# A change to a kernel

A Trainium2 kernel in Tile for eight cores. Each change is traced through the code before it is run; then its result is given, and at the end why.

## The inputs

From the reference program:

~~~python
D_MODEL = 1024
BATCH = 1
SEQ = 256
DEPTH = 2
D_MIX = D_MODEL
N_MIXERS = 4
D_GROUP = D_MIX // N_MIXERS
HEADS_PER_MIXER = 4
HEAD_DIM = D_GROUP // HEADS_PER_MIXER
POOL_WINDOWS = (2, 4, 8, 16)
CONV_WIDTH = 3
CHUNK = 128
D_FF = 2816
D_IN = D_GROUP * 7
SPLITS = tuple(D_GROUP * i for i in (1, 2, 3, 4, 5, 6))
ALPHA = (2 * DEPTH) ** 0.25
BETA = (8 * DEPTH) ** -0.25
LN_EPS = 1e-5
kernel_name = "hybrid_headgroup_fourier_pool_conv_gmlp_encoder"
_drawn_inputs = setup_float32
def setup_float32(seed: int = 0) -> dict:
    key = jax.random.key(0)
    ks = jax.random.split(key, 24)
    L = DEPTH
    def nrm(k, shape, scale):
        return jax.random.normal(k, shape, jnp.float32) * scale
    return {
        "x": nrm(ks[0], (BATCH, SEQ, D_MODEL), 1.0),
        "ffn1_w_gate": nrm(ks[1], (L, D_MODEL, D_FF), D_MODEL ** -0.5),
        "ffn1_w_up": nrm(ks[2], (L, D_MODEL, D_FF), D_MODEL ** -0.5),
        "ffn1_w_down": nrm(ks[3], (L, D_FF, D_MODEL), BETA * D_FF ** -0.5),
        "ln1_g": 1.0 + nrm(ks[4], (L, D_MODEL), 0.05),
        "ln1_b": nrm(ks[5], (L, D_MODEL), 0.02),
        "mix_w_in": nrm(ks[6], (L, D_MODEL, D_IN), D_MODEL ** -0.5),
        "pool_w": nrm(ks[7], (L, HEADS_PER_MIXER, HEAD_DIM, HEAD_DIM), HEAD_DIM ** -0.5),
        "pool_scale": 1.0 + nrm(ks[8], (L, D_GROUP), 0.1),
        "conv_w": nrm(ks[9], (L, CONV_WIDTH, D_GROUP), CONV_WIDTH ** -0.5),
        "gmlp_ln_g": 1.0 + nrm(ks[10], (L, D_GROUP), 0.05),
        "gmlp_ln_b": nrm(ks[11], (L, D_GROUP), 0.02),
        "gmlp_w_s": nrm(ks[12], (L, HEADS_PER_MIXER, CHUNK, CHUNK), CHUNK ** -0.5),
        "gmlp_b_s": 1.0 + nrm(ks[13], (L, HEADS_PER_MIXER, CHUNK), 0.02),
        "mix_w_out": nrm(ks[14], (L, D_MIX, D_MODEL), BETA * D_MIX ** -0.5),
        "ln2_g": 1.0 + nrm(ks[15], (L, D_MODEL), 0.05),
        "ln2_b": nrm(ks[16], (L, D_MODEL), 0.02),
        "ffn2_w_gate": nrm(ks[17], (L, D_MODEL, D_FF), D_MODEL ** -0.5),
        "ffn2_w_up": nrm(ks[18], (L, D_MODEL, D_FF), D_MODEL ** -0.5),
        "ffn2_w_down": nrm(ks[19], (L, D_FF, D_MODEL), BETA * D_FF ** -0.5),
        "ln3_g": 1.0 + nrm(ks[20], (L, D_MODEL), 0.05),
        "ln3_b": nrm(ks[21], (L, D_MODEL), 0.02),
    }
def setup_float32(seed=0):
    import zlib
    import numpy as np
    out = dict(_drawn_inputs(seed))
    spreads = {}
    factors = {'pool_scale': 10.966, 'gmlp_ln_g': 17.499, 'gmlp_ln_b': 43.366, 'gmlp_b_s': 22.001}
    for name, (base, spread) in spreads.items():
        noise = np.random.default_rng([zlib.crc32(name.encode()), seed]).standard_normal(out[name].shape)
        drawn = base * np.exp(spread * noise) if base else spread * noise
        out[name] = __import__('jax').numpy.asarray(drawn.astype(out[name].dtype))
    for name, factor in factors.items():
        out[name] = (out[name] * factor).astype(out[name].dtype)
    return out
def setup_inputs():
    return {k: jnp.asarray(v).astype(jnp.bfloat16) for k, v in setup_float32(0).items()}
~~~

## The kernel

This version passes the check below.

~~~python
import numpy as np
import ml_dtypes
from concourse import mybir
import concourse.bass as bass
BF = mybir.dt.bfloat16
F32 = mybir.dt.float32
AF = mybir.ActivationFunctionType
ALU = mybir.AluOpType
ENG = mybir.EngineType
DEPTH = 2
D = 1024
FF = 352
FT = ((0, 128), (128, 128), (256, 96))
ALPHA = (2 * DEPTH) ** 0.25
EPS = 1e-5
GROUP = [list(range(8))]
NB = 6
def input_shard_spec():
    ax = ("core_a", "core_b", "hbm")
    return {
        "ffn1_w_gate": (None, None, ax),
        "ffn1_w_up": (None, None, ax),
        "ffn1_w_down": (None, ax, None),
        "ffn2_w_gate": (None, None, ax),
        "ffn2_w_up": (None, None, ax),
        "ffn2_w_down": (None, ax, None),
    }
def _tables():
    bf = ml_dtypes.bfloat16
    s = np.arange(256)
    ang = 2 * np.pi * ((s[:, None] * s[None, :]) % 256) / 256
    dft_seq = np.concatenate([np.cos(ang) / 16, -np.sin(ang) / 16], axis=1).astype(bf)
    j = np.arange(64)
    a2 = 2 * np.pi * ((j[:, None] * j[None, :]) % 64) / 64
    cd, sd = np.cos(a2) / 8, np.sin(a2) / 8
    dft_head = np.stack(
        [np.concatenate([cd[:, 32 * q:32 * q + 32], sd[:, 32 * q:32 * q + 32]], axis=1) for q in range(2)]
    ).astype(bf)
    bands = []
    t = np.arange(256)
    for w in (2, 4, 8, 16):
        lo = np.clip(t - w // 2, 0, 256)
        hi = np.clip(t + w - w // 2, 0, 256)
        m = ((s[:, None] >= lo[None, :]) & (s[:, None] < hi[None, :])) / (hi - lo)[None, :]
        bands.append(m - np.eye(256))
    own = np.zeros((8, 96, 12))
    for r in range(8):
        for j in range(3):
            for l in range(DEPTH):
                for q in range(2):
                    own[r, (2 * j + q) * 16 + l * 8 + r, 4 * j + 2 * l + q] = 1
    return dft_seq, dft_head, np.stack(bands).astype(bf), own.astype(bf)
def kernel(tc, ins, outs):
    nc = tc.nc
    V, A, G, PE, SP = nc.vector, nc.scalar, nc.gpsimd, nc.tensor, nc.sync
    dft_seq_np, dft_head_np, bands_np, own_sel_np = _tables()
    dft_seq = nc.inline_tensor(dft_seq_np, name="dft_seq")
    dft_head = nc.inline_tensor(dft_head_np, name="dft_head")
    bands = nc.inline_tensor(bands_np, name="bands")
    own_sel = nc.inline_tensor(own_sel_np, name="own_sel")
    identb_d = nc.inline_tensor(np.eye(128).astype(ml_dtypes.bfloat16), name="ident_b")
    pid = nc.sync.partition_id()
    grp = pid // 2
    par = pid % 2
    gpid = nc.gpsimd.partition_id()
    ggrp = gpid // 2
    gpar = gpid % 2
    x_in, out = ins["x"], outs[0]
    LNS = ("ln1", "ln2", "ln3")
    with tc.sbuf_pool(name="w", bufs=1) as wp, tc.sbuf_pool(name="xb", bufs=1) as xp, \
            tc.sbuf_pool(name="tmp", bufs=2) as tp, tc.psum_pool(name="ps", bufs=1) as pp:
        def T(shape, dt, name):
            return wp.tile(shape, dt, name=name)
        def psum(shape, dt, tag, bufs, name):
            return pp.tile(shape, dt, tag=tag, bufs=bufs, name=name)
        def gu_bank(shape, name):
            return psum(shape, F32, "gu", 3, name)
        def misc_bank(shape, name, dt=F32):
            return psum(shape, dt, "misc", 3, name)
        state = {"anchor": None}
        def load(dst, src):
            ins_ = SP.dma_start(out=dst, in_=src)
            if state["anchor"] is not None:
                tc.add_manual_dep(
                    ins_.ins, state["anchor"].ins.name,
                    mybir.DependencyInfo(mybir.DependencyClass.Sync, mybir.DependencyReason.DATA), reason="pace")
            return ins_
        identb = T([128, 128], BF, "identb")
        xn = T([128, 2, D], BF, "xn")
        xo = T([128, 2, 128], BF, "xo")
        A.dma_start(out=identb[:], in_=identb_d[:, :])
        SP.dma_start(out=xn[:, 0, :], in_=x_in[0, 0:128, :])
        SP.dma_start(out=xn[:, 1, :], in_=x_in[0, 128:256, :])
        wgf = [T([128, 8 * FF + 32], BF, f"wg{i}") for i in range(4)]
        wg = [t[:, 0:8 * FF].rearrange("p (k f) -> p k f", k=8) for t in wgf]
        wuf = [T([128, 8 * FF + 32], BF, f"wu{i}") for i in range(4)]
        wu = [t[:, 0:8 * FF].rearrange("p (k f) -> p k f", k=8) for t in wuf]
        wd = [T([128, 3, D], BF, f"wd{i}") for i in range(4)]
        def ffn_loads(i):
            l, nm = i // 2, ("ffn1", "ffn2")[i % 2]
            g = ins[nm + "_w_gate"][l].rearrange("(k p) f -> p k f", p=128)
            u = ins[nm + "_w_up"][l].rearrange("(k p) f -> p k f", p=128)
            dn = ins[nm + "_w_down"][l]
            r = []
            for k in range(0, 8, 2):
                r.append(lambda k=k: load(wg[i][:, k:k + 2, :], g[:, k:k + 2, :]))
                r.append(lambda k=k: load(wu[i][:, k:k + 2, :], u[:, k:k + 2, :]))
            r.append(lambda: load(wd[i][:, 0, :], dn[0:128, :]))
            r.append(lambda: load(wd[i][:, 1, :], dn[128:256, :]))
            r.append(lambda: load(wd[i][0:96, 2, :], dn[256:352, :]))
            return r
        wap = [T([128, 8, 128], BF, f"wap{l}") for l in range(DEPTH)]
        wn = [T([128, 8, 384], BF, f"wn{l}") for l in range(DEPTH)]
        wt = [T([128, 8, 128], BF, f"wt{l}") for l in range(DEPTH)]
        wo = [T([128, D], BF, f"wo{l}") for l in range(DEPTH)]
        fold = [T([128, 96], BF, f"fold{l}") for l in range(DEPTH)]
        convd = [T([128, 3, 128], BF, f"convd{l}") for l in range(DEPTH)]
        wst = [T([128, 128], BF, f"wst{l}") for l in range(DEPTH)]
        wsr = T([128, DEPTH, 128], BF, "wsr")
        bse = T([128, DEPTH, 128], BF, "bse")
        cw = T([64, DEPTH, 3], BF, "cw")
        pw = T([128, DEPTH, 32], BF, "pw")
        psc = T([128, DEPTH, 32], BF, "psc")
        gmg = T([128, DEPTH, 32], BF, "gmg")
        gmb = T([128, DEPTH, 32], BF, "gmb")
        dseq = T([128, 2, 512], BF, "dseq")
        band = T([128, 2, 256], BF, "band")
        lnr = T([96, 128], BF, "lnr")
        ownsel = T([96, 12], BF, "ownsel")
        def mix_loads(l):
            wi = ins["mix_w_in"][l].rearrange("(k p) c -> p k c", p=128)
            wo_d = ins["mix_w_out"][l].rearrange("(m r) d -> m r d", m=4)
            r = []
            r.append(lambda: load(wap[l][:, :, 0:64], wi[:, :, bass.ds(grp * 64, 64)]))
            r.append(lambda: load(wap[l][:, :, 64:128], wi[:, :, bass.ds(grp * 64 + 256, 64)]))
            for q in range(4):
                r.append(lambda q=q: load(wt[l][:, :, 32 * q:32 * q + 32], wi[:, :, bass.ds(pid * 32 + 256 * (q + 2), 32)]))
            r.append(lambda: load(wn[l][:, :, 96:128], wi[:, :, bass.ds(pid * 32 + 1536, 32)]))
            for k in range(0, 8, 4):
                r.append(lambda k=k: load(wn[l][:, k:k + 4, 128:384], wi[:, k:k + 4, 1536:1792]))
            for p, m in enumerate((2, 0, 1, 3)):
                r.append(lambda p=p, m=m: load(wo[l][32 * p:32 * p + 32, :],
                                               wo_d[m:m + 1, bass.ds(pid * 32, 32), :].rearrange("o r d -> (o r) d")))
            return r
        for t in (*wgf, *wuf):
            V.memset(t[:, 8 * FF:8 * FF + 32], 0.0)
        warm = T([128, 512], BF, "warm")
        V.memset(warm[:], 0.0)
        ones_b = T([128, 1], BF, "ones_b")
        V.memset(ones_b[:], 1.0 / D)
        e_bs = T([128, 128], BF, "e_bs")
        V.memset(e_bs[:], 0.0)
        V.memset(e_bs[0:1, 96:128], 1.0)
        mhalf = T([128, 1], F32, "mhalf")
        V.memset(mhalf[:], -0.5)
        epsln = T([128, 1], F32, "epsln")
        V.memset(epsln[:], EPS / ALPHA ** 2)
        lm = [T([128, 128], BF, f"lm{h}") for h in range(2)]
        for h in range(2):
            V.memset(lm[h][:], 0.0)
            V.memset(lm[h][:, 3:4], 1.0)
        qall = [T([128, 416], BF, f"qall{h}") for h in range(2)]
        vn = [T([128, 128], BF, f"vn{h}") for h in range(2)]
        zc = T([128, 258], BF, "zc")
        gbx = T([128, NB - 1, 8, 2], BF, "gbx")
        gbp = [T([128, 8, 128], BF, f"gbp{l}") for l in range(DEPTH)]
        selx = T([96, 6, 128], BF, "selx")
        corrx = T([128, 6, 128], BF, "corrx")
        cct = [T([128, 2, 128], BF, f"cct{t}") for t in range(3)]
        for t in (fold[0], bse):
            G.memset(t[:], 0.0)
        small = []
        for i, nm in enumerate(LNS):
            for j, q in enumerate(("g", "b")):
                small.append((lnr[(2 * i + j) * 16:(2 * i + j) * 16 + 16, :], ins[f"{nm}_{q}"].rearrange("l (k p) -> (l k) p", p=128)))
        small.append((ownsel[:], own_sel[bass.ds(gpid, 1), :, :].rearrange("o r c -> (o r) c")))
        small.append((fold[0][0:64, 0:64], dft_head[bass.ds(gpar, 1), :, :].rearrange("o c j -> (o c) j")))
        small.append((pw[64:128, :, :], ins["pool_w"][:, bass.ds(ggrp, 1), :, bass.ds(gpar * 32, 32)].rearrange("l o c j -> (o c) l j")))
        small.append((psc[64:128, :, :], ins["pool_scale"][None, :, bass.ds(gpid * 32, 32)].to_broadcast([64, DEPTH, 32])))
        small.append((wsr[:], ins["gmlp_w_s"][:, bass.ds(ggrp, 1), :, :].rearrange("l o q k -> (o q) l k")))
        small.append((cw[32:64, :, :], ins["conv_w"][:, :, bass.ds(gpid * 32, 32)].rearrange("l k c -> c l k")))
        small.append((bse[0:1, :, :], ins["gmlp_b_s"][:, bass.ds(ggrp, 1), :].rearrange("l o q -> o l q")))
        small.append((gmg[:], ins["gmlp_ln_g"][None, :, bass.ds(gpid * 32, 32)].to_broadcast([128, DEPTH, 32])))
        small.append((gmb[:], ins["gmlp_ln_b"][None, :, bass.ds(gpid * 32, 32)].to_broadcast([128, DEPTH, 32])))
        for dst, src in small:
            G.dma_start(out=dst, in_=src)
        for t in (fold[1], selx, *cct, *qall, *vn, zc, *convd, *gbp):
            G.memset(t[:], 0.0)
        ml0, ml1 = mix_loads(0), mix_loads(1)
        big = ffn_loads(0) + [lambda: load(xo[:], x_in[0, :, bass.ds(pid * 128, 128)].rearrange("(t p) c -> p t c", p=128))] + ml0[:9]
        for i, f in enumerate(big):
            f()
        queue = [lambda: load(dseq[:], dft_seq[:, :].rearrange("(t p) c -> p t c", p=128)),
                 lambda: load(band[:], bands[bass.ds(grp, 1), :, :].rearrange("o (t p) c -> p (o t) c", p=128))]
        queue += ml0[9:] + ffn_loads(1) + ml1[:2] + ffn_loads(2) + ml1[2:] + ffn_loads(3)
        def pace(anchor, n):
            state["anchor"] = anchor
            for _ in range(n):
                if queue:
                    queue.pop(0)()
        corrg = [T([128, 2, 384], BF, f"corrg{i}") for i in range(2)]
        corrn = [T([128, 384], BF, f"corrn{l}") for l in range(DEPTH)]
        corrt = T([128, 128], BF, "corrt")
        lnown = T([128, 12], F32, "lnown")
        def bufs(shape, dt, nm):
            return [[xp.tile(shape, dt, name=f"{nm}{b}{h}") for h in range(2)] for b in range(NB)]
        def two(shape, dt, nm):
            t = [[xp.tile(shape, dt, name=f"{nm}{b}{h}") for h in range(2)] for b in range(2)]
            return [t[b % 2] for b in range(NB)]
        ysend, yrecv = two([128, 8, 128], BF, "ys"), bufs([128, 8, 128], BF, "yr")
        zsend = two([128, 128], BF, "zs")
        zrecv = bufs([128, 8, 128], BF, "zr")
        ssend, srecv = two([128, 2], F32, "ss"), bufs([128, 8, 2], F32, "sr")
        osend = [xp.tile([128, 128], BF, name=f"os{h}") for h in range(2)]
        shared = [t[:] for g_ in (yrecv, zrecv, srecv) for r in g_ for t in r]
        xt0 = xp.tile([128, 8, 256], BF, name="xt0")
        xres = [[xp.tile([128, 128], BF, name=f"xres{p}{h}") for h in range(2)] for p in range(2)]
        rows = [[xp.tile([128, 128], BF, name=f"rows{p}{h}") for h in range(2)] for p in range(2)]
        rbc = [[xp.tile([128, 128], BF, name=f"rbc{p}{h}") for h in range(2)] for p in range(2)]
        rs = [xp.tile([128, 1], F32, name=f"rs{h}") for h in range(2)]
        rsb = [xp.tile([128, 1], BF, name=f"rsb{h}") for h in range(2)]
        epsv = [xp.tile([128, 1], F32, name=f"epsv{h}") for h in range(2)]
        with tc.collective(replica_groups=GROUP, shared_outs=shared, sems=3 * 2 * NB) as cc, \
                tc.manual_schedule(engines={ENG.PE, ENG.DVE, ENG.Activation, ENG.Pool}):
            sem_i = [0]
            def exchange(dst, src, **kw):
                s = cc.sems[sem_i[0]]
                sem_i[0] += 1
                inc = cc.remote_dma_broadcast_einops(dst, src, remote_sem=s, **kw)
                cc.wait_inc(s, inc, acquire=[dst])
            def all_gather(dst, src):
                exchange(dst, src, repeat="R p f -> S p R f")
            def all_to_all(dst, src):
                exchange(dst, src, rearrange="R p S f -> S p R f")
            def warm_up(n):
                w = misc_bank([128, 512], "wps")
                for i in range(n):
                    PE.matmul(w[:], warm[:, 0:128], warm[:], start=True, stop=True)
            def initial():
                for h in range(2):
                    for kk in range(0, 8, 4):
                        t = misc_bank([128, 4, 128], "tps", BF)
                        for k in range(4):
                            PE.transpose(t[:, k, :], xn[:, h, (kk + k) * 128:(kk + k + 1) * 128], identb[:])
                        if kk:
                            A.activation(xt0[:, kk:kk + 4, 128 * h:128 * h + 128], t[:], AF.Copy)
                        else:
                            V.tensor_copy(xt0[:, kk:kk + 4, 128 * h:128 * h + 128], t[:])
            def prep_own():
                t = misc_bank([128, 2, 128], "tps", BF)
                for h in range(2):
                    PE.transpose(t[:, h, :], xo[:, h, :], identb[:])
                for h in range(2):
                    A.activation(xres[1][h][:], t[:, h, :], AF.Copy)
                o = misc_bank([128, 12], "ops")
                PE.matmul(o[:], lnr[:], ownsel[:], start=True, stop=True)
                V.tensor_copy(lnown[:], o[:])
            def prep_ln():
                t = misc_bank([128, 96], "tps", BF)
                PE.transpose(t[:], lnr[:], identb[0:96, 0:96])
                tv = t[:].rearrange("p (j q l k) -> p j l q k", j=3, q=2, l=DEPTH)
                for b, (j, l) in enumerate(((0, 0), (1, 0), (2, 0), (0, 1), (1, 1))):
                    V.tensor_copy(gbx[:, b].rearrange("p k q -> p q k"), tv[:, j, l])
                for l in range(DEPTH):
                    V.tensor_copy(gbp[l][:, :, 0:2].rearrange("p k q -> p q k"), tv[:, 0, l])
                V.tensor_copy(selx[:, 0:5, 2:4], ownsel[:, 0:10].rearrange("p (a q) -> p a q", q=2))
                V.tensor_copy(selx[:, 5, 0:2], ownsel[:, 10:12])
            def prep_corrx():
                for a0, n in ((0, 4), (4, 2)):
                    t = misc_bank([128, 4, 128], "cps")
                    for a in range(n):
                        PE.matmul(t[:, a, :], selx[:, a0 + a, :], lnr[:], start=True, stop=True)
                    A.activation(corrx[:, a0:a0 + n, :], t[:, 0:n, :], AF.Copy)
            def prep_mix_small(l):
                if l:
                    G.tensor_copy(fold[l][0:64, 0:64], fold[0][0:64, 0:64])
                G.tensor_tensor(fold[l][64:128, 64:96], pw[64:128, l, :], psc[64:128, l, :], ALU.mult)
                cwf = tp.tile([64, 3], F32, name="cwf")
                G.tensor_copy(cwf[32:64, :], cw[32:64, l, :])
                for k in range(3):
                    G.tensor_scalar(convd[l][32:64, k, 0:32], identb[32:64, 32:64], cwf[32:64, k:k + 1], None, ALU.mult)
            def prep_mix_fold(l):
                for kk in range(0, 8, 4):
                    t = misc_bank([128, 4, 128], "tps", BF)
                    for k in range(4):
                        PE.transpose(t[:, k, :], wap[l][:, kk + k, :], identb[:])
                    wapt = tp.tile([128, 4, 128], BF, name="wapt")
                    V.tensor_copy(wapt[:], t[:])
                    f = misc_bank([128, 4, 96], "fps")
                    for k in range(4):
                        PE.matmul(f[:, k, :], wapt[:, k, :], fold[l][:], start=True, stop=True)
                    A.activation(wn[l][:, kk:kk + 4, 0:96], f[:], AF.Copy)
            def prep_mix_ws(l):
                t = misc_bank([128, 128], "tps", BF)
                PE.transpose(t[:], wsr[:, l, :], identb[:])
                A.activation(wst[l][:], t[:], AF.Copy)
            def down_send(b, h, lhs, rhs, nk, scale, groups):
                ys = [psum([128, 4, 128], F32, "y", 2, "yps") for _ in range(2)]
                first = None
                for ks in groups:
                    for q in range(2):
                        for d in range(4):
                            for k in ks:
                                m = PE.matmul(ys[q][:, d, :], lhs(k, 4 * q + d), rhs(k), start=(k == 0 and d == 0), stop=(k == nk - 1 and d == 3))
                                first = first or m
                V.tensor_scalar(ysend[b][h][:, 0:4, :], ys[0][:], scale, None, ALU.mult)
                A.activation(ysend[b][h][:, 4:8, :], ys[1][:], AF.Copy, scale=scale)
                all_to_all(yrecv[b][h][:], ysend[b][h][:])
                return first
            class Red:
                def __init__(self, b, h, j, l, corr_prev, last=False):
                    self.b, self.h, self.j, self.l, self.cp, self.last = b, h, j, l, corr_prev, last
                def sums(self):
                    b, h, p = self.b, self.h, (self.b + 1) % 2
                    z = misc_bank([128, 128], "zps")
                    first = PE.matmul(z[:], identb[:], xres[p][h][:], start=True, stop=False)
                    if self.cp is not None:
                        PE.matmul(z[:], corrx[:, self.cp, :], rows[p][h][:], start=False, stop=False)
                    for r in range(8):
                        PE.matmul(z[:], identb[:], yrecv[b][h][:, r, :], start=False, stop=(r == 7))
                    c = 4 * self.j + 2 * self.l
                    zb = tp.tile([128, 2, 128], BF, name="zb")
                    A.activation(zsend[b][h][:], z[:], AF.Copy, scale=lnown[:, c:c + 1])
                    if not self.last:
                        all_gather(zrecv[b][h][:], zsend[b][h][:])
                    A.activation(zb[:, 0, :], z[:], AF.Copy)
                    A.activation(zb[:, 1, :], z[:], AF.Square)
                    self.zb = zb
                    return first
                def stats(self):
                    b, h = self.b, self.h
                    s = misc_bank([128, 2], "sps")
                    for i in range(2):
                        PE.matmul(s[:, i:i + 1], self.zb[:, i, :], ones_b[:], start=True, stop=True)
                    V.tensor_copy(ssend[b][h][:], s[:])
                    all_gather(srecv[b][h][:], ssend[b][h][:])
                def all(self):
                    self.sums()
                    self.stats()
            def chain(b, h):
                st = tp.tile([128, 2], F32, name="st")
                V.tensor_reduce(st[:], srecv[b][h][:].rearrange("p r s -> p s r"), mybir.AxisListType.X, ALU.add)
                msq = tp.tile([128, 1], F32, name="msq")
                V.scalar_tensor_tensor(msq[:], st[:, 0:1], st[:, 0:1], epsln[:], ALU.mult, ALU.subtract)
                var = tp.tile([128, 1], F32, name="var")
                V.tensor_tensor(var[:], st[:, 1:2], msq[:], ALU.subtract)
                G.tensor_tensor(rs[h][:], var[:], mhalf[:], ALU.pow)
                V.tensor_scalar(lm[h][:, 0:1], st[:, 0:1], -1.0, None, ALU.mult)
                V.tensor_scalar(epsv[h][:], var[:], EPS, None, ALU.mult)
                V.tensor_copy(rsb[h][:], rs[h][:])
                V.tensor_tensor(lm[h][:, 1:2], var[:], rs[h][:], ALU.mult)
                V.scalar_tensor_tensor(lm[h][:, 2:3], st[:, 0:1], -1.0, rs[h][:], ALU.mult, ALU.mult)
            def chain_bc(b, h):
                p = b % 2
                t = misc_bank([128, 128], "bps")
                first = PE.matmul(t[:], rsb[h][:].to_broadcast([128, 128]), identb[:], start=True, stop=True)
                V.tensor_copy(rbc[p][h][:], t[:])
                t = misc_bank([128, 128], "bps")
                PE.matmul(t[:], lm[h][:], identb[:], start=True, stop=True)
                A.activation(rows[p][h][:], t[:], AF.Copy)
                return first
            def residual(b, h):
                p = b % 2
                V.tensor_tensor(xres[p][h][:], zsend[b][h][:], rbc[p][h][:], ALU.mult)
            class Ffn:
                def __init__(self, b, i):
                    self.b, self.i, self.g, self.ht, self.e = b, i, {}, {}, {}
                def mm(self, h, t, j):
                    f0, fn = FT[t]
                    if j == 0:
                        self.g[h, t] = gu_bank([128, 2, 128], "gps")
                    g, w, z = self.g[h, t], (wgf, wuf)[j][self.i], zrecv[self.b - 1][h]
                    first = None
                    for k in range(8):
                        m = PE.matmul(g[:, j, :], w[:, k * FF + f0:k * FF + f0 + 128], z[:, k, :], start=(j == 0 and k == 0), stop=False)
                        first = first or m
                    return first
                def gu(self, h, t):
                    m = self.mm(h, t, 0)
                    self.mm(h, t, 1)
                    return m
                def prep_corr(self):
                    for t, (f0, fn) in enumerate(FT):
                        c = misc_bank([128, 2, 2], "gbps")
                        for j, w in enumerate((wgf, wuf)):
                            for k in range(8):
                                PE.matmul(c[:, j, :], w[self.i][:, k * FF + f0:k * FF + f0 + 128], gbx[:, self.b - 1, k, :], start=(j == 0 and k == 0), stop=(j == 1 and k == 7))
                        V.tensor_copy(cct[t][:, :, 0:2], c[:])
                    for t in range(3):
                        c = misc_bank([128, 2, 128], "cps")
                        for j in range(2):
                            PE.matmul(c[:, j, :], cct[t][:, j, :], identb[:], start=(j == 0), stop=(j == 1))
                        A.activation(corrg[self.b % 2][:, :, 128 * t:128 * t + 128], c[:], AF.Copy)
                def corr(self, h, t):
                    f0, fn = FT[t]
                    p = (self.b - 1) % 2
                    for j in range(2):
                        PE.matmul(self.g[h, t][:, j, :], corrg[self.b % 2][:, j, 128 * t:128 * t + 128], rows[p][h][:], start=False, stop=(j == 1))
                def ep(self, h, t):
                    f0, fn = FT[t]
                    p = (self.b - 1) % 2
                    if h not in self.ht:
                        self.ht[h] = tp.tile([128, 3, 128], BF, name="ht")
                    g = self.g.pop((h, t))
                    tg = tp.tile([128, 128], BF, name=f"tg{t}")
                    tu = tp.tile([128, 128], BF, name=f"tu{t}")
                    sg = tp.tile([128, 128], BF, name=f"sg{t}")
                    V.tensor_tensor(tg[0:fn, :], g[0:fn, 0, :], rbc[p][h][0:fn, :], ALU.mult)
                    A.activation(sg[0:fn, :], tg[0:fn, :], AF.Silu)
                    V.tensor_tensor(tu[0:fn, :], g[0:fn, 1, :], rbc[p][h][0:fn, :], ALU.mult)
                    self.e[t] = (tu, sg)
                def ht_(self, h, t):
                    fn = FT[t][1]
                    tu, sg = self.e.pop(t)
                    V.tensor_tensor(self.ht[h][0:fn, t, :], tu[0:fn, :], sg[0:fn, :], ALU.mult)
                def first_gu(self):
                    i = self.i
                    self.gs = [gu_bank([128, 2, 256], "gps0") for _ in range(3)]
                    for k in range(8):
                        for t, (f0, fn) in enumerate(FT):
                            for j, w in enumerate((wg[i], wu[i])):
                                PE.matmul(self.gs[t][0:fn, j, :], w[:, k, f0:f0 + fn], xt0[:, k, :], start=(k == 0 and j == 0), stop=(k == 7 and j == 1))
                def first_ep(self, h):
                    ht = tp.tile([128, 3, 128], BF, name="ht")
                    self.ht[h] = ht
                    for t, (f0, fn) in enumerate(FT):
                        sg = tp.tile([128, 128], BF, name=f"sg{t}")
                        A.activation(sg[0:fn, :], self.gs[t][0:fn, 0, 128 * h:128 * h + 128], AF.Silu)
                        V.tensor_tensor(ht[0:fn, t, :], self.gs[t][0:fn, 1, 128 * h:128 * h + 128], sg[0:fn, :], ALU.mult)
                def down(self, h, groups=((0, 1), (2,))):
                    ht, i = self.ht[h], self.i
                    return down_send(self.b, h, lambda k, d: wd[i][0:FT[k][1], k, d * 128:(d + 1) * 128],
                                     lambda k: ht[0:FT[k][1], k, :], 3, 0.5 / ALPHA, groups)
                def half(self, h, red, n1, n2):
                    pace(self.gu(h, 0), n1)
                    chain(self.b - 1, h)
                    self.gu(h, 1)
                    chain_bc(self.b - 1, h)
                    self.mm(h, 2, 0)
                    self.corr(h, 0)
                    self.ep(h, 0)
                    self.corr(h, 1)
                    self.mm(h, 2, 1)
                    self.corr(h, 2)
                    self.ep(h, 1)
                    self.ht_(h, 0)
                    if red is not None:
                        red.sums()
                    self.ep(h, 2)
                    self.ht_(h, 1)
                    if red is not None:
                        red.stats()
                    self.ht_(h, 2)
                    residual(self.b - 1, h)
                    pace(self.down(h), n2)
            class Mix:
                def __init__(self, b, l):
                    self.b, self.l, self.n, self.t, self.gbu = b, l, {}, {}, {}
                def projt(self, h):
                    l, z = self.l, zrecv[self.b - 1][h]
                    t = gu_bank([128, 128], "tpp")
                    first = None
                    for k in range(8):
                        m = PE.matmul(t[:], wt[l][:, k, :], z[:, k, :], start=(k == 0), stop=False)
                        first = first or m
                    self.t[h] = t
                    return first
                def prep_corr(self):
                    l = self.l
                    c = misc_bank([128, 2], "gbps")
                    for k in range(8):
                        PE.matmul(c[:], wt[l][:, k, :], gbx[:, self.b - 1, k, :], start=(k == 0), stop=(k == 7))
                    V.tensor_copy(cct[0][:, 0, 0:2], c[:])
                    n = misc_bank([128, 384], "cps")
                    for k in range(8):
                        PE.matmul(n[:], gbp[l][:, k, :], wn[l][:, k, :], start=(k == 0), stop=(k == 7))
                    A.activation(corrn[l][:], n[:], AF.Copy)
                    c = misc_bank([128, 128], "cps")
                    PE.matmul(c[:], cct[0][:, 0, :], identb[:], start=True, stop=True)
                    A.activation(corrt[:], c[:], AF.Copy)
                def projn(self, h):
                    l, z = self.l, zrecv[self.b - 1][h]
                    v = gu_bank([128, 288], "vps")
                    for k in range(8):
                        PE.matmul(v[:], z[:, k, :], wn[l][:, k, 96:384], start=(k == 0), stop=False)
                    q = gu_bank([128, 96], "qps")
                    for k in range(8):
                        PE.matmul(q[:], z[:, k, :], wn[l][:, k, 0:96], start=(k == 0), stop=False)
                    self.n[h] = (v, q)
                def ep(self, h):
                    l, p = self.l, (self.b - 1) % 2
                    n, t = self.n.pop(h), self.t.pop(h)
                    v, q = n
                    PE.matmul(v[:], rows[p][h][:], corrn[l][:, 96:384], start=False, stop=True)
                    PE.matmul(q[:], rows[p][h][:], corrn[l][:, 0:96], start=False, stop=True)
                    PE.matmul(t[:], corrt[:], rows[p][h][:], start=False, stop=True)
                    bst = tp.tile([128, 6], F32, name="bst")
                    V.bn_stats(bst[:], v[:, 32:288])
                    mv = tp.tile([128, 2], F32, name="mv")
                    V.bn_aggr(mv[:], bst[:])
                    ve = tp.tile([128, 1], F32, name="ve")
                    V.tensor_tensor(ve[:], mv[:, 1:2], epsv[h][:], ALU.add)
                    fv = tp.tile([128, 1], F32, name="fv")
                    G.tensor_tensor(fv[:], ve[:], mhalf[:], ALU.pow)
                    A.activation(qall[h][:, 32:416].rearrange("p (a c) -> p a c", c=128)[:, :, 0:32],
                                 q[:].rearrange("p (a c) -> p a c", c=32), AF.Copy, scale=rs[h][:])
                    tt = tp.tile([128, 128], BF, name=f"tt{h}")
                    V.tensor_tensor(tt[:], t[:], rbc[p][h][:], ALU.mult)
                    hs = tp.tile([64, 128], BF, name="hs")
                    A.activation(hs[32:64, :], tt[64:96, :], AF.Copy)
                    vt = tp.tile([128, 32], F32, name="vt")
                    V.scalar_tensor_tensor(vt[:], v[:, 0:32], mv[:, 0:1], gmg[:, l, :], ALU.subtract, ALU.mult)
                    V.tensor_tensor(zc[32:64, 1 + 128 * h:129 + 128 * h], tt[32:64, :], hs[32:64, :], ALU.mult)
                    V.scalar_tensor_tensor(vn[h][:, 96:128], vt[:], fv[:], gmb[:, l, :], ALU.mult, ALU.add)
                    G.memset(tt[32:64, :], 1.0)
                    G.memset(tt[64:96, :], 1.0)
                    self.gbu[h] = tt
                def out(self, h):
                    l = self.l
                    c = slice(128 * h, 128 * h + 128)
                    y = misc_bank([128, 128], "yp")
                    PE.matmul(y[:], e_bs[:], bse[:, l, :], start=True, stop=False)
                    for s in range(2):
                        PE.matmul(y[:], qall[s][:, 0:128], dseq[:, s, 128 * h:128 * h + 128], start=False, stop=False)
                        PE.matmul(y[:], qall[s][:, 128:256], dseq[:, s, 256 + 128 * h:384 + 128 * h], start=False, stop=False)
                        PE.matmul(y[:], qall[s][:, 224:352], band[:, s, c], start=False, stop=False)
                    for k in range(3):
                        PE.matmul(y[:], convd[l][:, k, :], zc[:, k + 128 * h:k + 128 * h + 128], start=False, stop=False)
                    PE.matmul(y[:], vn[h][:], wst[l][:], start=False, stop=True)
                    yt = tp.tile([128, 128], BF, name="yt")
                    V.tensor_tensor(yt[:], y[:], self.gbu[h][:], ALU.mult)
                    self.yt = yt
                def down(self, h):
                    l, yt = self.l, self.yt
                    return down_send(self.b, h, lambda k, d: wo[l][:, d * 128:(d + 1) * 128], lambda k: yt[:], 1, 1.0 / ALPHA, ((0,),))
            warm_up(5)
            initial()
            f0 = Ffn(0, 0)
            f0.first_gu()
            f0.first_ep(0)
            f0.first_ep(1)
            f0.down(0, ((0, 1, 2),))
            f0.down(1, ((0, 1, 2),))
            prep_own()
            r0, pend = Red(0, 0, 0, 0, None), Red(0, 1, 0, 0, None)
            pace(r0.sums(), 6)
            prep_ln()
            r0.stats()
            prep_mix_small(0)
            prep_mix_fold(0)
            b = 1
            for l in range(DEPTH):
                mx = Mix(b, l)
                pace(mx.projt(0), 3)
                mx.projn(0)
                chain(b - 1, 0)
                pace(pend.sums(), 2)
                chain_bc(b - 1, 0)
                pend.stats()
                if l == 0:
                    mx.prep_corr()
                mx.ep(0)
                residual(b - 1, 0)
                pace(mx.projt(1), 3)
                mx.projn(1)
                chain(b - 1, 1)
                if l == 0:
                    prep_mix_ws(0)
                    prep_corrx()
                pace(chain_bc(b - 1, 1), 3)
                mx.ep(1)
                residual(b - 1, 1)
                mx.out(0)
                pace(mx.down(0), 1)
                mx.out(1)
                pace(mx.down(1), 3)
                f = Ffn(b + 1, 2 * l + 1)
                f.prep_corr()
                Red(b, 0, 1, l, l).all()
                Red(b, 1, 1, l, l).all()
                if l + 1 < DEPTH:
                    prep_mix_small(l + 1)
                    prep_mix_fold(l + 1)
                    prep_mix_ws(l + 1)
                b += 1
                pend = None
                prev = DEPTH + l
                blocks = [(2 * l + 1, 2, l)]
                if l + 1 < DEPTH:
                    blocks.append((2 * l + 2, 0, l + 1))
                for i, j, ll in blocks:
                    last = i == 3
                    f.half(0, pend, 3, 3)
                    f.half(1, Red(b, 0, j, ll, prev, last), 3, 2)
                    pend = Red(b, 1, j, ll, prev, last)
                    prev = DEPTH * j + ll
                    b += 1
                    if i == 2 * l + 1 and l + 1 < DEPTH:
                        f = Ffn(b, i + 1)
                        f.prep_corr()
                if l + 1 < DEPTH:
                    Mix(b, l + 1).prep_corr()
            pend.all()
            for h in range(2):
                p = (NB - 1) % 2
                chain(NB - 1, h)
                t = misc_bank([128, 128], "bps")
                PE.matmul(t[:], lm[h][:], identb[:], start=True, stop=True)
                V.tensor_copy(rows[p][h][:], t[:])
                o = misc_bank([128, 128], "ops")
                PE.matmul(o[:], zsend[NB - 1][h][:], identb[:], start=True, stop=False)
                PE.matmul(o[:], rows[p][h][:], corrx[:, 5, :], start=False, stop=True)
                A.activation(osend[h][:], o[:], AF.Copy, scale=rs[h][:])
                all_gather(zrecv[NB - 1][h][:], osend[h][:])
                SP.dma_start(out=out[0, 128 * h:128 * h + 128, :], in_=zrecv[NB - 1][h][:].rearrange("p r c -> p (r c)"))
~~~

## The check

Each version is built for the chip and then run in the instruction-level simulator with its race detector on. The run must end, and the outputs must be finite and agree with the reference within bounds. A version can fail by a data race, a semaphore race, a deadlock, NaN or inf, wrong values, a read of memory that it has not written, or a refusal by the build. The simulator fills memory that was never written with NaN and refuses most reads of bytes that still belong to an earlier tile. Tile gives a tile its slot at its first write; tiles of one tag take their slots in the order in which the code first writes them, while other ready work may be reordered; a deadlock over slots is found when the kernel is built. The race detector takes semaphore waits and drains, with what follows from them, as order. Queue order serves between TensorE's matmuls and transposes, except in the row-tile case below; on another engine it does not order a compute instruction's write after an earlier compute instruction's read, whatever the distance. It also counts as data races, when nothing orders them, two engines on one PSUM bank and 32-partition quadrant, reads included; two matmuls from different row tiles of one tiling mode into one bank and quadrant; and two Pool instructions in which different Q7 cores both read or both write the same 16 partitions, the cores being counted from each operand's start partition. A wait on an engine's compute instruction covers its earlier compute instructions. Most reads of SBUF or PSUM bytes last written under another tensor's name are refused, padding included.

## Change 1, to the kernel above

~~~diff
--- before.py
+++ after.py
@@ -142,8 +142,6 @@
                 r.append(lambda p=p, m=m: load(wo[l][32 * p:32 * p + 32, :],
                                                wo_d[m:m + 1, bass.ds(pid * 32, 32), :].rearrange("o r d -> (o r) d")))
             return r
-        for t in (*wgf, *wuf):
-            V.memset(t[:, 8 * FF:8 * FF + 32], 0.0)
         warm = T([128, 512], BF, "warm")
         V.memset(warm[:], 0.0)
         ones_b = T([128, 1], BF, "ones_b")
@@ -182,14 +180,19 @@
         small.append((bse[0:1, :, :], ins["gmlp_b_s"][:, bass.ds(ggrp, 1), :].rearrange("l o q -> o l q")))
         small.append((gmg[:], ins["gmlp_ln_g"][None, :, bass.ds(gpid * 32, 32)].to_broadcast([128, DEPTH, 32])))
         small.append((gmb[:], ins["gmlp_ln_b"][None, :, bass.ds(gpid * 32, 32)].to_broadcast([128, DEPTH, 32])))
-        for dst, src in small:
+        for dst, src in small[:10]:
             G.dma_start(out=dst, in_=src)
-        for t in (fold[1], selx, *cct, *qall, *vn, zc, *convd, *gbp):
+        for t in (*gbp, selx):
+            V.memset(t[:], 0.0)
+        for t in (*wgf, *wuf):
+            V.memset(t[:, 8 * FF:8 * FF + 32], 0.0)
+        for t in (fold[1], *convd, *qall, *vn, zc, *cct):
             G.memset(t[:], 0.0)
         ml0, ml1 = mix_loads(0), mix_loads(1)
         big = ffn_loads(0) + [lambda: load(xo[:], x_in[0, :, bass.ds(pid * 128, 128)].rearrange("(t p) c -> p t c", p=128))] + ml0[:9]
         for i, f in enumerate(big):
             f()
+        late = [lambda d=d: G.dma_start(out=d[0], in_=d[1]) for d in small[10:]]
         queue = [lambda: load(dseq[:], dft_seq[:, :].rearrange("(t p) c -> p t c", p=128)),
                  lambda: load(band[:], bands[bass.ds(grp, 1), :, :].rearrange("o (t p) c -> p (o t) c", p=128))]
         queue += ml0[9:] + ffn_loads(1) + ml1[:2] + ffn_loads(2) + ml1[2:] + ffn_loads(3)
@@ -279,25 +282,30 @@
                 G.tensor_copy(cwf[32:64, :], cw[32:64, l, :])
                 for k in range(3):
                     G.tensor_scalar(convd[l][32:64, k, 0:32], identb[32:64, 32:64], cwf[32:64, k:k + 1], None, ALU.mult)
-            def prep_mix_fold(l):
-                for kk in range(0, 8, 4):
+            class Fold:
+                def __init__(self, l):
+                    self.l = l
+                def t(self, kk):
                     t = misc_bank([128, 4, 128], "tps", BF)
                     for k in range(4):
-                        PE.transpose(t[:, k, :], wap[l][:, kk + k, :], identb[:])
-                    wapt = tp.tile([128, 4, 128], BF, name="wapt")
-                    V.tensor_copy(wapt[:], t[:])
+                        PE.transpose(t[:, k, :], wap[self.l][:, kk + k, :], identb[:])
+                    self.w = tp.tile([128, 4, 128], BF, name="wapt")
+                    V.tensor_copy(self.w[:], t[:])
+                def m(self, kk):
                     f = misc_bank([128, 4, 96], "fps")
                     for k in range(4):
-                        PE.matmul(f[:, k, :], wapt[:, k, :], fold[l][:], start=True, stop=True)
-                    A.activation(wn[l][:, kk:kk + 4, 0:96], f[:], AF.Copy)
+                        PE.matmul(f[:, k, :], self.w[:, k, :], fold[self.l][:], start=True, stop=True)
+                    A.activation(wn[self.l][:, kk:kk + 4, 0:96], f[:], AF.Copy)
             def prep_mix_ws(l):
                 t = misc_bank([128, 128], "tps", BF)
                 PE.transpose(t[:], wsr[:, l, :], identb[:])
                 A.activation(wst[l][:], t[:], AF.Copy)
-            def down_send(b, h, lhs, rhs, nk, scale, groups):
+            def down_send(b, h, lhs, rhs, nk, scale, groups, mid=None):
                 ys = [psum([128, 4, 128], F32, "y", 2, "yps") for _ in range(2)]
                 first = None
                 for ks in groups:
+                    if mid is not None and ks[0]:
+                        mid()
                     for q in range(2):
                         for d in range(4):
                             for k in ks:
@@ -343,8 +351,8 @@
                 msq = tp.tile([128, 1], F32, name="msq")
                 V.scalar_tensor_tensor(msq[:], st[:, 0:1], st[:, 0:1], epsln[:], ALU.mult, ALU.subtract)
                 var = tp.tile([128, 1], F32, name="var")
+                V.scalar_tensor_tensor(rs[h][:], st[:, 1:2], msq[:], mhalf[:], ALU.subtract, ALU.pow)
                 V.tensor_tensor(var[:], st[:, 1:2], msq[:], ALU.subtract)
-                G.tensor_tensor(rs[h][:], var[:], mhalf[:], ALU.pow)
                 V.tensor_scalar(lm[h][:, 0:1], st[:, 0:1], -1.0, None, ALU.mult)
                 V.tensor_scalar(epsv[h][:], var[:], EPS, None, ALU.mult)
                 V.tensor_copy(rsb[h][:], rs[h][:])
@@ -427,14 +435,21 @@
                         sg = tp.tile([128, 128], BF, name=f"sg{t}")
                         A.activation(sg[0:fn, :], self.gs[t][0:fn, 0, 128 * h:128 * h + 128], AF.Silu)
                         V.tensor_tensor(ht[0:fn, t, :], self.gs[t][0:fn, 1, 128 * h:128 * h + 128], sg[0:fn, :], ALU.mult)
-                def down(self, h, groups=((0, 1), (2,))):
+                def down(self, h, groups=((0, 1), (2,)), mid=None):
                     ht, i = self.ht[h], self.i
                     return down_send(self.b, h, lambda k, d: wd[i][0:FT[k][1], k, d * 128:(d + 1) * 128],
-                                     lambda k: ht[0:FT[k][1], k, :], 3, 0.5 / ALPHA, groups)
-                def half(self, h, red, n1, n2):
+                                     lambda k: ht[0:FT[k][1], k, :], 3, 0.5 / ALPHA, groups, mid)
+                def half(self, h, red, n1, n2, mid=(), pre=None):
+                    mid = list(mid)
                     pace(self.gu(h, 0), n1)
+                    if pre is not None:
+                        pre()
+                    if mid:
+                        mid.pop(0)()
                     chain(self.b - 1, h)
                     self.gu(h, 1)
+                    if mid:
+                        mid.pop(0)()
                     chain_bc(self.b - 1, h)
                     self.mm(h, 2, 0)
                     self.corr(h, 0)
@@ -448,11 +463,9 @@
                         red.sums()
                     self.ep(h, 2)
                     self.ht_(h, 1)
-                    if red is not None:
-                        red.stats()
                     self.ht_(h, 2)
                     residual(self.b - 1, h)
-                    pace(self.down(h), n2)
+                    pace(self.down(h, mid=red.stats if red is not None else None), n2)
             class Mix:
                 def __init__(self, b, l):
                     self.b, self.l, self.n, self.t, self.gbu = b, l, {}, {}, {}
@@ -498,10 +511,8 @@
                     V.bn_stats(bst[:], v[:, 32:288])
                     mv = tp.tile([128, 2], F32, name="mv")
                     V.bn_aggr(mv[:], bst[:])
-                    ve = tp.tile([128, 1], F32, name="ve")
-                    V.tensor_tensor(ve[:], mv[:, 1:2], epsv[h][:], ALU.add)
                     fv = tp.tile([128, 1], F32, name="fv")
-                    G.tensor_tensor(fv[:], ve[:], mhalf[:], ALU.pow)
+                    V.scalar_tensor_tensor(fv[:], mv[:, 1:2], epsv[h][:], mhalf[:], ALU.add, ALU.pow)
                     A.activation(qall[h][:, 32:416].rearrange("p (a c) -> p a c", c=128)[:, :, 0:32],
                                  q[:].rearrange("p (a c) -> p a c", c=32), AF.Copy, scale=rs[h][:])
                     tt = tp.tile([128, 128], BF, name=f"tt{h}")
@@ -539,26 +550,35 @@
             f0.first_gu()
             f0.first_ep(0)
             f0.first_ep(1)
+            prep_mix_small(0)
             f0.down(0, ((0, 1, 2),))
+            fd = Fold(0)
+            fd.t(0)
+            prep_own()
             f0.down(1, ((0, 1, 2),))
-            prep_own()
+            fd.m(0)
+            fd.t(4)
+            prep_ln()
             r0, pend = Red(0, 0, 0, 0, None), Red(0, 1, 0, 0, None)
             pace(r0.sums(), 6)
-            prep_ln()
+            for d in late:
+                d()
+            fd.m(4)
             r0.stats()
-            prep_mix_small(0)
-            prep_mix_fold(0)
+            pend.all()
             b = 1
             for l in range(DEPTH):
                 mx = Mix(b, l)
-                pace(mx.projt(0), 3)
-                mx.projn(0)
-                chain(b - 1, 0)
-                pace(pend.sums(), 2)
-                chain_bc(b - 1, 0)
-                pend.stats()
                 if l == 0:
                     mx.prep_corr()
+                pace(mx.projt(0), 3)
+                if l:
+                    pend.sums()
+                pace(mx.projn(0), 2)
+                if l:
+                    pend.stats()
+                chain(b - 1, 0)
+                chain_bc(b - 1, 0)
                 mx.ep(0)
                 residual(b - 1, 0)
                 pace(mx.projt(1), 3)
@@ -575,34 +595,38 @@
                 mx.out(1)
                 pace(mx.down(1), 3)
                 f = Ffn(b + 1, 2 * l + 1)
+                ra, rb = Red(b, 0, 1, l, l), Red(b, 1, 1, l, l)
+                ra.sums()
                 f.prep_corr()
-                Red(b, 0, 1, l, l).all()
-                Red(b, 1, 1, l, l).all()
-                if l + 1 < DEPTH:
-                    prep_mix_small(l + 1)
-                    prep_mix_fold(l + 1)
-                    prep_mix_ws(l + 1)
+                ra.stats()
+                rb.sums()
                 b += 1
                 pend = None
                 prev = DEPTH + l
                 blocks = [(2 * l + 1, 2, l)]
                 if l + 1 < DEPTH:
                     blocks.append((2 * l + 2, 0, l + 1))
-                for i, j, ll in blocks:
+                for n, (i, j, ll) in enumerate(blocks):
                     last = i == 3
-                    f.half(0, pend, 3, 3)
-                    f.half(1, Red(b, 0, j, ll, prev, last), 3, 2)
+                    extra = []
+                    if len(blocks) > 1 and n == 0:
+                        prep_mix_small(l + 1)
+                        fd = Fold(l + 1)
+                        extra = [lambda: fd.t(0), lambda: fd.m(0), lambda: fd.t(4), lambda: (fd.m(4), prep_mix_ws(l + 1))]
+                    f.half(0, pend, 3, 3, extra[:2], None if n else rb.stats)
+                    f.half(1, Red(b, 0, j, ll, prev, last), 3, 2, extra[2:])
                     pend = Red(b, 1, j, ll, prev, last)
                     prev = DEPTH * j + ll
                     b += 1
-                    if i == 2 * l + 1 and l + 1 < DEPTH:
-                        f = Ffn(b, i + 1)
+                    if n + 1 < len(blocks):
+                        f = Ffn(b, blocks[n + 1][0])
                         f.prep_corr()
                 if l + 1 < DEPTH:
                     Mix(b, l + 1).prep_corr()
-            pend.all()
             for h in range(2):
                 p = (NB - 1) % 2
+                if h:
+                    pend.all()
                 chain(NB - 1, h)
                 t = misc_bank([128, 128], "bps")
                 PE.matmul(t[:], lm[h][:], identb[:], start=True, stop=True)
~~~

### Trace

1. The diff, hunk by hunk.
- Padding memsets of `wgf`, `wuf` (columns 2816:2848) move later on VectorE.
- Only `small[:10]` is issued at the start. The rest (`wsr`, `cw`, `bse`, `gmg`, `gmb`) becomes `late`. The memsets of `gbp` and `selx` move to VectorE.
- `prep_mix_fold` becomes `Fold.t` and `Fold.m`: tags "misc" and `wapt`, writes to `wn[l][:, :, 0:96]`.
- `down_send` gains a `mid` hook before any group with `ks[0]` nonzero.
- `chain`: `rs[h]` is now a VectorE `scalar_tensor_tensor` with `ALU.subtract, ALU.pow`.
- `Ffn.half`: `pre` and `mid` hooks; `red.stats` moves inside `down`.
- `Mix.ep`: `fv` is now a VectorE `scalar_tensor_tensor` with `ALU.add, ALU.pow`.
- Prologue: `prep_mix_small(0)` moves up; `late` runs after `r0.sums()`; `pend.all()` moves up.
- Mix loop: `pace(mx.projn(0), 2)`; reductions and layer-1 preparation reordered.
- Final `pend.all()` moves to `h == 1`.

2. Counting `small`. The LN loop appends 3 × 2 = 6 entries (0 to 5). Then `ownsel` is 6, `fold[0]` 7, `pw` 8, `psc` 9, `wsr` 10, `cw` 11, `bse` 12, `gmg` 13, `gmb` 14. So `small[10:]` holds `wsr`, `cw`, `bse`, `gmg`, `gmb`.

3. Who writes each late tile before its first read?
- `wsr`: first read in `prep_mix_ws(0)`, inside the loop, after `for d in late: d()`. Written in time.
- `bse`: zeroed by `G.memset` at the start, row 0 loaded in `late`, read in `Mix.out`. In order.
- `gmg`, `gmb`: read in `Mix.ep`, after `late`.
- `cw`: read by `G.tensor_copy(cwf[32:64, :], cw[32:64, l, :])` in `prep_mix_small`. The new order is `f0.first_ep(1)`, `prep_mix_small(0)`, `f0.down(0, ...)`, and only much later `pace(r0.sums(), 6)` and `for d in late: d()`. Is there another writer of `cw`? The early memset covers `(fold[0], bse)`; the later ones cover `gbp`, `selx`, the paddings and `(fold[1], *convd, *qall, *vn, zc, *cct)`. `cw` is in none of them. The only write is `small[11]`, traced after the read. Tile then sees a read followed by a write and orders the DMA after the copy. The copy for l = 0 reads `cw[32:64, 0, :]`, 32 partitions × 3 bf16 values, which nothing has written. This holds on every schedule. If the read went through as NaN, `convd[0]` would carry NaN into `Mix.out`; the first event is the unwritten read itself. A tile gets its slot at its first write, so the builder could also object to a tile read before any write; the printed lines do not show this.

4. The other reads of `prep_mix_small(0)`. `pw[64:128]` and `psc[64:128]` are entries 8 and 9, in the early batch. `fold[0][64:128, 64:96]` is written after its memset. `convd` is zeroed in the GpSimd list before. Those close on `small[:10]`.

5. The two `ALU.pow` operations on VectorE. In `chain`, in0 `st[:, 1:2]`, pointer scalar `msq`, in1 `mhalf`: all fp32 SBUF, all starting at partition 0, so the start-partition rule for `scalar_tensor_tensor` in the Trainium skill, "VectorE: DVE Perf Modes", is met. The value is (E[z²] − (mean² − eps'))^−0.5, the same as `var` to the power `mhalf`. In `Mix.ep`, (`mv[:, 1:2]` + `epsv`)^−0.5 equals the removed pair. Is `pow` a legal second operation on VectorE? The Trainium skill, "Trainium Architecture — The Big Picture", lists transcendentals as something VectorE is not for, but does not say whether `pow` is accepted. This stays open as a possible refusal at build, which would come before any simulated read.

6. `pace(mx.projn(0), 2)`. `projn` has no return statement, so the anchor is None. `load` tests `if state["anchor"] is not None`, so two loads simply go without a pacing edge. No fault.

7. Is each queued load traced before its reader? The queue holds 2 + 4 + 11 + 2 + 11 + 11 + 11 = 52 entries: `dseq`, `band`, `wo[0]` (1–6), FFN 1 (7–17), `wap[1]` (18–19), FFN 2 (20–30), rest of mix 1 (31–41), FFN 3 (42–52). Pops: 6 in the prologue; layer 0 adds 3, 2, 3, 3, 1, 3 to reach 21. `Ffn(2, 1).prep_corr` needs up to 17, and `fd.t(0)` needs 19: both met. The first block adds 3+3+3+2 = 11 to reach 32; FFN 2's `prep_corr` needs its gate and up loads (to 27). The second block reaches 43; `Mix(4, 1).prep_corr` needs 31–37. Layer 1 adds 15, past 52, before FFN 3's `prep_corr`. All covered.

8. Layer-0 `mx.prep_corr()` now precedes `projt(0)`. It reads `wt[0]` and `wn[0]` (loaded in `ml0[:9]`, folded by `fd.m(0)` and `fd.m(4)`), and `gbx`, `gbp[0]` from `prep_ln`, all traced earlier. `prep_own` precedes `r0.sums`, which reads `xres[1]` and `lnown`.

9. Slots. "misc" has 3 banks. `fd.t(0)` takes one and frees it on the VectorE copy; `prep_own` takes two, both evacuated at once. In `down_send` with `mid`, the two "y" banks hold open groups while `stats` writes a "misc" bank; `start=True` there clears bits only in that other bank. `zb` has 2 slots: `ra.sums`, `ra.stats`, `rb.sums`, then `rb.stats` as `pre` in `half(0)`, before the next `sums` in `half(1)`. At most two are live. `wapt`: `t(0)`, `m(0)`, `t(4)`, `m(4)`, each `m` reading the latest `self.w`. No cycle.

10. Statistics order. `chain(b-1, 1)` in `half(1)` needs `srecv` from `rb.stats`, issued in `half(0)`. For l = 1, `pend.stats()` follows `projn(0)`, before `chain(3, 1)`. At the end `chain(5, 0)` uses `half(1)`'s reduction; `pend.all()` runs before `chain(5, 1)` and reads `rows[0][1]` and `xres[0][1]`, while the `h == 0` trip writes `rows[1][0]`. The exchange count is unchanged at 36 semaphores. `cct` is rewritten by `f.prep_corr` after `Mix.prep_corr` has consumed it.

11. Weighing. The read of `cw` before its only DMA (step 3) is certain and occurs in the prologue. A refusal over `pow` on VectorE (step 5), or over a tile read before its first write, would come earlier but is only possible from the printed lines. The forecast is a read of unwritten memory, with a build refusal second.

Verdict before the run: it reads memory that it has not written, or goes out of bounds (chance of passing: 2 in 100).

### Result

The version read memory that it had not written, or went out of bounds.

~~~text
concourse.bass_interp.WorkerFailure: Worker process crashed during simulation: 1 (exit code 1), 2 (exit code 1), 3 (exit code 1), 4 (exit code 1), 5 (exit code 1), 6 (exit code 1), 7 (exit code 1), 8 (exit code 1)
Worker 1 raised RuntimeError: Attempt to read data for sbuf tensor cw_144 (id: 37) accessed memory that's uninitialized
(The other workers' errors are in this exception's `raised`, and on stderr.)
~~~

## Trying a fix

Step 3 already found it: `cw_144` is the tile `cw`, entry 11 of `small`. `small[:10]` leaves its DMA to `late`, after `prep_mix_small(0)` has copied `cw[32:64, 0, :]`. The repair issues entry 11 with the early batch; the other four late entries are first read after `late` runs.

~~~diff
--- before.py
+++ after.py
@@ -181,5 +181,5 @@
         small.append((gmg[:], ins["gmlp_ln_g"][None, :, bass.ds(gpid * 32, 32)].to_broadcast([128, DEPTH, 32])))
         small.append((gmb[:], ins["gmlp_ln_b"][None, :, bass.ds(gpid * 32, 32)].to_broadcast([128, DEPTH, 32])))
-        for dst, src in small[:10]:
+        for dst, src in small[:10] + small[11:12]:
             G.dma_start(out=dst, in_=src)
         for t in (*gbp, selx):
@@ -193,5 +193,5 @@
         for i, f in enumerate(big):
             f()
-        late = [lambda d=d: G.dma_start(out=d[0], in_=d[1]) for d in small[10:]]
+        late = [lambda d=d: G.dma_start(out=d[0], in_=d[1]) for d in small[10:11] + small[12:]]
         queue = [lambda: load(dseq[:], dft_seq[:, :].rearrange("(t p) c -> p t c", p=128)),
                  lambda: load(band[:], bands[bass.ds(grp, 1), :, :].rearrange("o (t p) c -> p (o t) c", p=128))]
~~~

The early batch now holds eleven loads and `late` four, each entry once, so the copy of `cw` follows its DMA and waits for it. No tile is added. The failed run reached simulation, so the build took `ALU.pow` on VectorE. A later fault in the reordered reductions or in the values of `pow` could have been hidden; the recount of queue, slots and semaphores finds none. Chance of passing: 87 in 100.

The patched version stopped with an error in the simulator.

~~~text
concourse.bass_interp.WorkerFailure: Worker process crashed during simulation: 2 (exit code 1), 3 (exit code 1), 5 (exit code 1), 7 (exit code 1), 8 (exit code 1)
Worker 2 raised NotImplementedError: DVE TensorScalarPtr wait:S[DVE_88]>=48 out=[dt.float32@rs0_308_set:[[1, 128], [1, 1]]] in=[dt.float32@st_640_set+1:[[2, 128], [1, 1]], dt.float32@msq_642_set:[[1, 128], [1, 1]], dt.float32@mhalf_160_set:[[1, 128], [1, 1]]] op0=AluOpType.subtract reverse0=False op1=AluOpType.pow reverse1=False apply_transpose=False is_tensor_scalar_addr=False is_scalar_tensor_tensor=True is_tensor_tensor_scan=False negate_second_output=False  layer=timed_kernel: pow has no VectorE implementation on trn2 (neuron-cc rejects it); use GpSimd
(The other workers' errors are in this exception's `raised`, and on stderr.)
~~~

### A second try, on top of the first

The first fault is gone: no worker now reports `cw`, and the run reached another fault that it hid. Step 5 had left this one open. The message names a VectorE `scalar_tensor_tensor` writing `rs0` from `st` column 1, `msq` and `mhalf`, with subtract then pow, and says that pow has no VectorE implementation on trn2. That is the line that change 1 put into `chain` in place of `G.tensor_tensor(rs[h][:], var[:], mhalf[:], ALU.pow)`. The build had let it through, and the simulator refuses it when it first executes. The same slip stands in `Mix.ep`, where `fv` is computed with add then pow. The repair gives both powers to GpSimd, as the message advises, each after VectorE has made its base: `var` in `chain`, a restored `ve` in `Mix.ep`. The rest of the reordering stays.

~~~diff
--- before.py
+++ after.py
@@ -352,6 +352,6 @@
                 V.scalar_tensor_tensor(msq[:], st[:, 0:1], st[:, 0:1], epsln[:], ALU.mult, ALU.subtract)
                 var = tp.tile([128, 1], F32, name="var")
-                V.scalar_tensor_tensor(rs[h][:], st[:, 1:2], msq[:], mhalf[:], ALU.subtract, ALU.pow)
                 V.tensor_tensor(var[:], st[:, 1:2], msq[:], ALU.subtract)
+                G.tensor_tensor(rs[h][:], var[:], mhalf[:], ALU.pow)
                 V.tensor_scalar(lm[h][:, 0:1], st[:, 0:1], -1.0, None, ALU.mult)
                 V.tensor_scalar(epsv[h][:], var[:], EPS, None, ALU.mult)
@@ -513,5 +513,7 @@
                     V.bn_aggr(mv[:], bst[:])
                     fv = tp.tile([128, 1], F32, name="fv")
-                    V.scalar_tensor_tensor(fv[:], mv[:, 1:2], epsv[h][:], mhalf[:], ALU.add, ALU.pow)
+                    ve = tp.tile([128, 1], F32, name="ve")
+                    V.tensor_tensor(ve[:], mv[:, 1:2], epsv[h][:], ALU.add)
+                    G.tensor_tensor(fv[:], ve[:], mhalf[:], ALU.pow)
                     A.activation(qall[h][:, 32:416].rearrange("p (a c) -> p a c", c=128)[:, :, 0:32],
                                  q[:].rearrange("p (a c) -> p a c", c=32), AF.Copy, scale=rs[h][:])
~~~

No power is left on VectorE, and both GpSimd forms ran in the passing kernel. `ve` returns with its two slots, which fitted there. The new risk is Pool order: each power waits for statistics whose exchange is traced earlier on every core, so no wait should close a cycle. The moved reductions, the `mid` hook and the late loads have still not run to the end, so a third fault remains possible but unlikely. Chance of passing: 88 in 100.

The patched version passed the check.

The check passes, so both faults are cured and the rest of the reordering holds in this check; the patched version was not run on a chip. It gives up the two powers on VectorE, which cannot run there, and it takes back one of the five deferred DMAs, the load of `cw`. "no worker now reports `cw`" was not shown by that run: only worker 2's error is printed. The pass of a version with the same early load shows that the read of `cw` is cured. No hunk was tested alone.

## Why change 1 failed

Tile takes dependencies from the traced order: a read traced before the only write gets no wait on it, and the simulator refuses unwritten bytes. Before the change, `for dst, src in small:` loaded `cw` ahead of every reader. The second rule comes from the simulator: VectorE has no power operation on trn2. The build of this check let it through, though the message says that neuron-cc rejects it. `G.tensor_tensor` with `ALU.pow` had kept to it.

A chip would be harmed by the first fault too (not run): `convd[0]` is built once from `cwf`, so layer 0's convolution would use whatever SBUF held there.

The trace in hindsight. Step 3 decided the first result, and its facts hold; the build did not object to a tile read before its first write. Step 5 rightly left `pow` open, but placed a possible refusal at build, as step 11 does with "would come earlier". It came later, in simulation, once the read of `cw` was out of the way. Step 7 has one false count: `Ffn(2, 1).prep_corr` reads only the gate and up weights, entries 7–14; entries 15–17 are the `wd` loads. Its conclusion stands, since 21 entries are popped by then.

To carry over. When a change defers part of a list of DMAs by a slice and also moves preparation code earlier, count the indices, name each deferred tile, and check that its first read is traced after the deferred load. When it also moves an operation to another engine, check that the engine has it: a build that accepts the line does not show that it can run.
